# A change to a kernel

A Trainium2 kernel in Tile. Each change is traced through the code before it is run; then its result is given, and at the end why.

## The inputs

From the reference program:

~~~python
D_MODEL = 1024
BATCH = 1
SEQ = 256
DEPTH = 2
GRID_W = 64
CTX_LEN = 256
LN_EPS = 1e-5
HEAD_DIM = 64
N_HEADS_A = D_MODEL // (2 * HEAD_DIM)
V_DIM = 2 * HEAD_DIM
QK_W = N_HEADS_A * 2 * HEAD_DIM
V_W = N_HEADS_A * V_DIM
ATTN_OUT = V_W
ATTN_SCALE = HEAD_DIM ** -0.5
Q_BLOCK = 128
ROPE_BASE = 10000.0
ROPE_AXIS_PAIRS = HEAD_DIM // 4
CHUNK = 128
SGU_GROUPS = 4
SGU_W = D_MODEL // 2
SGU_GC = SGU_W // SGU_GROUPS
AB_IN = 2 * QK_W + V_W + 2 * SGU_W
AB_OUT = ATTN_OUT + SGU_W
AB_SPLITS = [QK_W, 2 * QK_W, 2 * QK_W + V_W, 2 * QK_W + V_W + SGU_W]
POOL_WINDOWS = (2, 4, 8, 16)
N_POOL_GROUPS = len(POOL_WINDOWS)
POOL_W = D_MODEL
POOL_GC = POOL_W // N_POOL_GROUPS
P_HEADS = 8
N_KEYS = 128
N_EXPERTS = N_KEYS * N_KEYS
P_TOPK = 16
D_KEY = 256
D_KEY_HALF = D_KEY // 2
PEER_BLOCK = 128
kernel_name = 'hybrid_diffattn_sgu_pool_peer_trunk'
_drawn_inputs = setup_inputs
def setup_inputs(seed: int = 0) -> dict:
    key = jax.random.key(seed)
    ks = jax.random.split(key, 24)
    n_even = (DEPTH + 1) // 2
    n_odd = DEPTH // 2
    beta = (8.0 * DEPTH) ** -0.25
    def nrm(k, shape, s):
        return jax.random.normal(k, shape, jnp.float32) * s
    return {
        'x': nrm(ks[0], (BATCH, SEQ, D_MODEL), 1.0),
        'c': nrm(ks[1], (BATCH, D_MODEL), 1.0),
        'ctx': nrm(ks[2], (BATCH, CTX_LEN, D_MODEL), 1.0),
        'c_ctx': nrm(ks[3], (D_MODEL,), 1.0),
        'ada_w': nrm(ks[4], (DEPTH, D_MODEL, 6 * D_MODEL), 0.5 * D_MODEL ** -0.5),
        'ada_b': nrm(ks[5], (DEPTH, 6 * D_MODEL), 0.02),
        'ln_g': 1.0 + nrm(ks[6], (DEPTH, 2, D_MODEL), 0.05),
        'ln_b': nrm(ks[7], (DEPTH, 2, D_MODEL), 0.02),
        'ab_w_in': nrm(ks[8], (n_even, D_MODEL, AB_IN), D_MODEL ** -0.5),
        'ab_w_out': nrm(ks[9], (n_even, AB_OUT, D_MODEL), beta * AB_OUT ** -0.5),
        'diff_lam': nrm(ks[10], (n_even, 4, HEAD_DIM), 0.1),
        'diff_norm_g': 1.0 + nrm(ks[11], (n_even, V_DIM), 0.05),
        'sgu_ln_g': 1.0 + nrm(ks[12], (n_even, SGU_W), 0.05),
        'sgu_ln_b': nrm(ks[13], (n_even, SGU_W), 0.02),
        'sgu_w': nrm(ks[14], (n_even, SGU_GROUPS, CHUNK, CHUNK), CHUNK ** -0.5),
        'sgu_b': 1.0 + nrm(ks[15], (n_even, SGU_GROUPS, CHUNK), 0.1),
        'pool_w_in': nrm(ks[16], (n_odd, D_MODEL, POOL_W), D_MODEL ** -0.5),
        'pool_w_grp': nrm(ks[17], (n_odd, N_POOL_GROUPS, POOL_GC, POOL_GC), POOL_GC ** -0.5),
        'pool_scale': 1.0 + nrm(ks[18], (n_odd, POOL_W), 0.1),
        'pool_w_out': nrm(ks[19], (n_odd, POOL_W, D_MODEL), beta * POOL_W ** -0.5),
        'peer_wq': nrm(ks[20], (DEPTH, D_MODEL, P_HEADS * D_KEY), D_MODEL ** -0.5),
        'peer_keys': nrm(ks[21], (DEPTH, P_HEADS, 2, N_KEYS, D_KEY_HALF), D_KEY_HALF ** -0.5),
        'peer_u': nrm(ks[22], (DEPTH, N_EXPERTS, D_MODEL), D_MODEL ** -0.5),
        'peer_v': nrm(ks[23], (DEPTH, N_EXPERTS, D_MODEL), beta),
    }
def setup_inputs(seed=0):
    import zlib
    import numpy as np
    out = dict(_drawn_inputs(seed))
    spreads = {}
    factors = {'ada_b': 2.857,
     'diff_lam': 5.657,
     'diff_norm_g': 7.875,
     'sgu_ln_g': 25.37,
     'sgu_ln_b': 48.688,
     'sgu_b': 7.365,
     'pool_scale': 5.159}
    for name, (base, spread) in spreads.items():
        noise = np.random.default_rng([zlib.crc32(name.encode()), seed]).standard_normal(out[name].shape)
        drawn = base * np.exp(spread * noise) if base else spread * noise
        out[name] = __import__('jax').numpy.asarray(drawn.astype(out[name].dtype))
    for name, factor in factors.items():
        out[name] = (out[name] * factor).astype(out[name].dtype)
    return out
~~~

## The kernel

This version passes the check below. Parts that the changes do not touch are left out, as marked.

~~~python
import math
from collections import deque
from contextlib import ExitStack
import numpy as np
import concourse.bass as bass
import concourse.tile as tile
from concourse import mybir
from concourse.masks import make_identity
FT = mybir.dt.float32
FR = mybir.dt.float32r
BF = mybir.dt.bfloat16
I32 = mybir.dt.int32
U32 = mybir.dt.uint32
AF = mybir.ActivationFunctionType
OP = mybir.AluOpType
AX = mybir.AxisListType
PSUM = bass.MemoryType.PSUM
D = 1024
S = 256
NK = 128
ALPHA = 4.0 ** 0.25
EPS = 1e-5
LAM_INIT = 0.8 - 0.6 * math.exp(0.0)
WINDOWS = (2, 4, 8, 16)
class Build:
    def __init__(self, tc, a, out):
# ... lines 27 to 33 stand in the diff
        self.items.append(dict(src=None, run=fn))
    def load(self, it):
        it["raw"] = self.stream.tile([128, 1024], FT, name="raw", bufs=4)
        self.nc.sync.dma_start(it["raw"], it["src"])
    def split(self, it):
# ... lines 39 to 42 left out
        lo = self.stream.tile([128, 1024], FR, name="lo", bufs=3)
        nc.scalar.activation(hi, it["raw"], AF.Copy)
        eng = nc.vector if it["lo"] == "v" else nc.gpsimd
        eng.tensor_sub(lo, it["raw"], hi.bitcast(FT))
        it["hi"], it["lo_t"] = hi, lo
    def work(self, budget):
        while self.bg and budget > 0:
# ... lines 50 to 58 stand in the diff
            it["n"] = n
        state = dict(loaded=0, cut=0)
        def ahead(n):
            while state["cut"] < min(n + 3, len(ws)):
                while state["loaded"] < min(state["cut"] + 4, len(ws)):
# ... lines 64 to 67 left out
        for it in self.items:
            if it["src"] is None:
                it["run"]()
                continue
            ahead(it["n"])
            if it["split"]:
# ... lines 74 to 84 stand in the diff
        mm(out, s[0], m[1], start=False, stop=False)
        mm(out, s[1], m[0], start=False, stop=stop)
    def parts(self, hi, lo, src):
        self.nc.scalar.activation(hi, src, AF.Copy)
        self.nc.vector.tensor_sub(lo, src, hi.bitcast(FT))
    def pt(self):
        return self.psum.tile([128, 512], FT, name="pt", bufs=4)
    def pa(self):
        return self.psum.tile([128, 512], FT, name="pa", bufs=4)
    def rsqrt(self, x, w):
# ... lines 95 to 106 stand in the diff
        w = src.shape[-1]
        st = p.tile([128, 2, 6], FT, name="ln_st", bufs=2)
        mv = p.tile([128, 2], FT, name="ln_mv", bufs=2)
        n = w // 512
        for j in range(n):
            nc.vector.bn_stats(st[:, j], src[:, 512 * j:512 * j + 512])
        nc.vector.bn_aggr(mv, st[:, :n])
        ve = p.tile([128, 1], FT, name="ln_ve", bufs=2)
        nc.vector.tensor_scalar(ve, mv[:, 1:2], EPS, None, op0=OP.add)
        rs = self.rsqrt(ve, 1)
        nc.vector.tensor_scalar(dst, src, mv[:, 0:1], rs, op0=OP.subtract, op1=OP.mult)
    def htiles(self):
        hi = [self.hpool.tile([128, 4, 256], FR, name="h", bufs=4) for _ in range(2)]
        lo = [self.hpool.tile([128, 4, 256], FR, name="h", bufs=4) for _ in range(2)]
# ... lines 121 to 123 left out
    def to_hT(self, pool, xh, sc, bi):
# ... lines 125 to 127 left out
        for nb in range(2):
            s = slice(128 * nb, 128 * nb + 128)
            for q in range(2):
# ... lines 131 to 134 left out
                for k in range(4):
                    kk = 4 * q + k
                    if k % 2:
                        nc.vector.tensor_scalar(full[q][:, k, s], p[:, 128 * k:128 * k + 128], sc[:, kk:kk + 1],
                                                bi[:, kk:kk + 1], op0=OP.mult, op1=OP.add)
                    else:
# ... lines 141 to 162 stand in the diff
        s = self.const.tile([128, 8], FT, name=f"hs{l}{m}")
        t = self.const.tile([128, 8], FT, name=f"hb{l}{m}")
        nc.vector.scalar_tensor_tensor(s, sc, 1.0, g, op0=OP.add, op1=OP.mult)
# ... lines 166 to 172 stand in the diff
                if i == 0:
                    acc[:] = [self.pa() for _ in range(4)]
                for nb in range(2):
                    s = stat(k, nb)
# ... lines 177 to 189 stand in the diff
            elif k == 1:
                st["sum"] = pool.tile([128, 1024], FT, name="aacc", bufs=1)
                nc.gpsimd.tensor_tensor(st["sum"], w, st["acc"], op=OP.add)
                st["acc"] = st["sum"]
            else:
                nc.gpsimd.tensor_tensor(st["acc"], w, st["acc"], op=OP.add)
        def end():
            acc = st["acc"]
            if kind == "col":
                p = self.pt()
                for k in range(8):
# ... lines 201 to 215 stand in the diff
            es.enter_context(tc.manual_schedule())
            self.const = es.enter_context(tc.tile_pool(name="const", bufs=1))
            self.small = es.enter_context(tc.tile_pool(name="small", bufs=1))
            self.hpool = es.enter_context(tc.tile_pool(name="hpool", bufs=1))
            self.stream = es.enter_context(tc.tile_pool(name="stream", bufs=1))
            self.psum = es.enter_context(tc.tile_pool(name="psum", bufs=1, space=PSUM))
            dram = es.enter_context(tc.tile_pool(name="dram", bufs=1, space=bass.MemoryType.DRAM))
            c = self.const
            self.ident = c.tile([128, 128], FT, name="ident")
            make_identity(nc, self.ident)
            self.ones = c.tile([128, 1], FT, name="ones")
# ... lines 227 to 254 left out
    def first(self, es):
        nc, tc, a = self.nc, self.tc, self.a
        st = {}
        px, pg, pt_, pl = ExitStack(), ExitStack(), ExitStack(), ExitStack()
        acc = []
        def start():
            P = st["P"] = px.enter_context(tc.tile_pool(name="first", bufs=1))
            G = st["G"] = pg.enter_context(tc.tile_pool(name="gate", bufs=1))
            st["hc"] = [P.tile([128, 4, 256], FR, name=f"hc{q}") for q in range(4)]
            st["rope"] = P.tile([128, 2, 256], FT, name="rope")
            nc.scalar.dma_start(st["rope"], a["rope"])
            st["perm"] = P.tile([128, 128], FT, name="perm")
# ... lines 267 to 292 left out
            st["cat"] = [P.tile([128, 12, 256], FR, name=f"cat{i}") for i in range(2)]
            st["uT"] = G.tile([128, 4, 256], FT, name="uT")
# ... lines 295 to 304 left out
                        row = st["G"].tile([2, 1024], FT, name="adrow", bufs=1)
# ... lines 306 to 315 left out
        for q in range(4):
            def run(raw, q=q):
# ... lines 318 to 327 left out
                self.parts(hi, lo, x)
                if q == 3:
                    P = st["P"]
# ... lines 331 to 339 stand in the diff
            for j, k in enumerate(ks):
                cs = slice(w * j, w * j + w)
# ... lines 342 to 350 left out
        for t in range(4):
            def run(hi, lo, t=t):
# ... lines 353 to 376 left out
            t = st["G"].tile([128, 4, 128], FT, name="sgt", bufs=2)
            nc.vector.tensor_add(t, p.rearrange("p (g c) -> p g c", g=4), st["sgu_b"].rearrange("p (g c) -> p g c", g=4))
            nc.vector.tensor_mul(t, t, st["uT"][:, :, s])
            self.parts(st["cat"][0][:, 8:12, s], st["cat"][1][:, 8:12, s], t)
        for t in range(4):
            def run(hi, lo, t=t):
                if t % 2 == 0:
                    st["gu"] = self.pa()
                transposed(hi, lo, [(st["gu"][:, 256 * (t % 2):256 * (t % 2) + 256], self.h)])
                if t % 2:
                    nc.scalar.activation(st["uT"][:, t - 1:t + 1], st["gu"].rearrange("p (a b) -> p a b", a=2), AF.Gelu_apprx_tanh)
            def after(t=t):
                ada_step()
                if t == 3:
                    for nb in range(2):
                        spatial(nb)
                    pg.close()
                    T = st["T"] = pt_.enter_context(tc.tile_pool(name="attn", bufs=1))
            self.item(w[n], run, after=after)
# ... lines 396 to 410 stand in the diff
            mx = T.tile([128, 2, 4], FT, name="amx", bufs=3)
            e = []
            q, k = st["q", g], st["k", g]
            for m in range(2):
                ms = slice(64 * m, 64 * m + 64)
# ... lines 416 to 427 left out
        def turn(g, h, nb):
            T = st["T"]
            if nb == 0:
                st["aT", g, h] = [T.tile([128, 4, 256], FR, name=f"aT{i}", bufs=2) for i in range(2)]
            e = st.pop(("e", g, h, nb))
            p = self.pt()
            for b in range(4):
                nc.tensor.transpose(p[:, 128 * b:128 * b + 128], e[:, 128 * b:128 * b + 128], self.ident)
            s = slice(128 * nb, 128 * nb + 128)
            aT = st["aT", g, h]
            self.parts(aT[0][:, :, s], aT[1][:, :, s], p.rearrange("p (a b) -> p a b", a=4))
        def mix(g, h):
            T = st["T"]
            aT = st.pop(("aT", g, h))
            v = st["v", g]
            if h == 0:
                st["sq"] = T.tile([128, 2, 256], FT, name="sq", bufs=2)
                st["og"] = T.tile([128, 2, 256], FT, name="og", bufs=2)
            p = self.pt()
            hs = slice(128 * h, 128 * h + 128)
            for b in range(4):
                self.mm3(p[:, :256], (v[0][:, b, hs], v[1][:, b, hs]), (aT[0][:, b], aT[1][:, b]), b == 0, b == 3)
            nc.scalar.activation(st["sq"][:, h], p[:, :256], AF.Square)
            nc.scalar.activation(st["og"][:, h], p[:, :256], AF.Copy, scale=st["ng8"])
# ... lines 452 to 479 stand in the diff
                    p = self.pa()
                    transposed(hi, lo, [(p[:, :256], self.h), (p[:, 256:], hc)])
                    st["p"] = p
                def after(g=g, t=t):
                    if t == 0:
                        T = st["T"]
                        st["k", g] = [T.tile([128, 2, 512], FR, name=f"kT{i}", bufs=2) for i in range(2)]
                        st["q", g] = [T.tile([128, 2, 256], FR, name=f"qT{i}", bufs=2) for i in range(2)]
                        st["v", g] = [T.tile([128, 4, 256], FR, name=f"v{i}", bufs=2) for i in range(2)]
                    ada_step()
# ... lines 490 to 496 stand in the diff
                    st["p"] = self.pa()
                    transposed(hi, lo, [(st["p"][:, :256], self.h)])
# ... lines 499 to 505 stand in the diff
                    if t == 0:
                        st["pv"] = [self.pa() for _ in range(4)]
                    f = [lambda k: self.h(k, slice(0, 128)), lambda k: self.h(k, slice(128, 256)),
                         lambda k: hc(k, slice(0, 128)), lambda k: hc(k, slice(128, 256))]
                    natural(list(range(4 * t, 4 * t + 4)), 256, hi, lo, [(p[:, :256], x) for p, x in zip(st["pv"], f)])
                    if t == 1:
# ... lines 512 to 558 stand in the diff
        pA, pR, pG, pV = ExitStack(), ExitStack(), ExitStack(), ExitStack()
        acc = []
        def start():
            st["A"] = [pA.enter_context(tc.tile_pool(name="A0", bufs=1)).tile([128, 64, 256], FT, name="A0")]
            st["R"] = pR.enter_context(tc.tile_pool(name="route", bufs=1))
            G = st["G"] = pG.enter_context(tc.tile_pool(name="gmap", bufs=1, side="right"))
            R = st["R"]
            st["topv"] = R.tile([128, 2, 8, 2, 16], FT, name="topv")
            st["topi"] = R.tile([128, 2, 8, 2, 16], U32, name="topi")
            st["best"] = R.tile([128, 2, 8, 16], FT, name="best")
            st["pos"] = R.tile([128, 2, 8, 16], U32, name="pos")
# ... lines 570 to 577 stand in the diff
            for k in range(8):
                cs = slice(128 * k, 128 * k + 128)
# ... lines 580 to 582 left out
            for k in range(8):
                cs = slice(128 * k, 128 * k + 128)
# ... lines 585 to 597 stand in the diff
            for nb in range(2):
                s = slice(128 * nb, 128 * nb + 128)
# ... lines 600 to 618 stand in the diff
            v = st["topv"][:, nb, h]
            cd = st["R"].tile([128, 80], FT, name="cand", bufs=2)
            nc.vector.tensor_scalar(cd[:, 0:16], v[:, 1], v[:, 0, 0:1], None, op0=OP.add)
            nc.vector.tensor_tensor(cd[:, 16:72].rearrange("p (a b) -> p a b", b=8), v[:, 0, 1:8][:, :, None].to_broadcast([128, 7, 8]),
                                    v[:, 1, 0:8][:, None, :].to_broadcast([128, 7, 8]), op=OP.add)
            nc.vector.tensor_scalar(cd[:, 72:80], v[:, 0, 8:16], v[:, 1, 0:1], None, op0=OP.add)
            top16(st["best"][:, nb, h], st["pos"][:, nb, h], cd)
        def decode_a():
            R = st["R"]
            W = [128, 256]
            pos = st["pos"].rearrange("p a b c -> p (a b c)")
# ... lines 630 to 667 left out
        def turn():
            R = st["R"]
# ... lines 670 to 675 left out
            for nb in range(2):
                nc.tensor.transpose(p[:, 128 * nb:128 * nb + 128], st["best"][:, nb].rearrange("p a b -> p (a b)"), self.ident)
            g = R.tile([128, 256], FT, name="gt")
            nc.vector.tensor_copy(g, p[:, :256])
            for i in range(3):
# ... lines 681 to 688 stand in the diff
            def wide(x):
# ... lines 690 to 718 stand in the diff
                    st["p"] = self.pa()
                tile_mm(st["p"][:, 256 * (j % 2):256 * (j % 2) + 256], hi, lo)
            def after(j=j):
# ... lines 722 to 776 stand in the diff
            nc.scalar.dma_start(st["row"], self.growd[l][1].to_broadcast([128, 1024]))
            st["ada"] = deque()
            if l == 0:
                for j, kind in ((0, "col"), (1, "col"), (2, "row"), (3, "col"), (4, "col"), (5, "row")):
                    st["ada"].extend(self.ada(V, 1, j, kind, self.adac[:, 1, j] if kind == "col" else self.growd[1][j // 3]))
        self.hook(middle)
        def gate_tiles(g):
# ... lines 784 to 810 stand in the diff
    def second(self, es):
        nc, tc, a = self.nc, self.tc, self.a
        st = {}
        px = ExitStack()
        z, acc = [], []
        def start():
# ... lines 817 to 823 stand in the diff
            st["xs"] = P.tile([128, 2, 1024], FT, name="xs")
            rows = []
            for x in ("ln_g", "ln_b"):
                r = P.tile([128, 1024], FT, name=x)
                nc.scalar.dma_start(r, a[x][0, 1:2].to_broadcast([128, 1024]))
                rows.append(r)
            for nb in range(2):
                nc.gpsimd.tensor_tensor(st["xs"][:, nb], t[nb], rows[0], op=OP.mult)
                nc.gpsimd.tensor_tensor(st["xs"][:, nb], st["xs"][:, nb], rows[1], op=OP.add)
            st["grow"] = P.tile([128, 1024], FT, name="grow")
# ... lines 834 to 841 left out
        rows = [a["pool_w_in"][128 * k:128 * k + 128] for k in range(8)]
# ... lines 843 to 849 left out
        for nb in range(2):
# ... lines 851 to 866 left out
        for t in range(2):
            def run(hi, lo, t=t):
                for gg in range(2):
# ... lines 870 to 879 left out
                    self.parts(st["y"][0][:, 2 * g:2 * g + 2], st["y"][1][:, 2 * g:2 * g + 2], st["yf"][:, 2 * g:2 * g + 2])
            self.item(a["pool_w_grp"][t], run)
        rows = [a["pool_w_out"][128 * k:128 * k + 128] for k in range(8)]
        def stat(k, nb):
            s = slice(128 * nb, 128 * nb + 128)
# ... lines 885 to 908 stand in the diff
            for x in ("ln_g", "ln_b"):
                r = P.tile([128, 1024], FT, name=x)
                nc.scalar.dma_start(r, a[x][1, 1:2].to_broadcast([128, 1024]))
                rows.append(r)
# ... lines 913 to 917 left out
def _constants():
    pos = np.arange(S)
# ... lines 920 to 922 left out
    rope = np.stack([np.concatenate([cos] * 4), np.concatenate([-sin, sin] * 2)], axis=1)
    perm = np.zeros((128, 128))
# ... lines 925 to 934 left out
    return dict(rope=rope.astype(f), perm=perm.astype(f), pool_m=np.ascontiguousarray(pm).astype(f))
def _layout(i):
# ... lines 937 to 955 left out
    a["diff_norm_g"] = g["diff_norm_g"].reshape(128, 1)
    a["sgu_ln_g"], a["sgu_ln_b"] = g["sgu_ln_g"], g["sgu_ln_b"]
    a["sgu_wT"] = g["sgu_w"][0].transpose(2, 0, 1).reshape(128, 512)
    a["sgu_b"] = g["sgu_b"].reshape(1, 512)
    a["pool_w_in"], a["pool_w_out"] = g["pool_w_in"][0], g["pool_w_out"][0]
# ... lines 961 to 967 stand in the diff
    return {k: c(v) for k, v in a.items()}
def program(nc, arrays):
    a = {}
    for k, v in arrays.items():
        a[k] = nc.dram_tensor("in_" + k, v.shape, mybir.dt.from_np(v.dtype), kind="ExternalInput").ap()
# ... lines 973 to 983 left out
~~~

## The check

Each version is built for the chip and then run in the instruction-level simulator with its race detector on. The run must end, and the outputs must be finite and agree with the reference within bounds. A version can fail by a data race, a semaphore race, a deadlock, NaN or inf, wrong values, a read of memory that it has not written, or a refusal by the build. The simulator fills memory that was never written with NaN and refuses most reads of bytes that still belong to an earlier tile. Tile gives a tile its slot at its first write; tiles of one tag take their slots in the order in which the code first writes them, while other ready work may be reordered; a deadlock over slots is found when the kernel is built.

## Change 1, to the kernel above

~~~diff
--- before.py
+++ after.py
@@ -27,7 +27,7 @@
         self.tc, self.nc, self.a, self.out = tc, tc.nc, a, out
         self.items = []
         self.bg = deque()
-        self.pos = 0
+        self.next = []
     def item(self, src, run, split=True, budget=2.0, lo="v", after=None):
         self.items.append(dict(src=src, run=run, split=split, budget=budget, lo=lo, after=after))
     def hook(self, fn):
@@ -50,9 +50,17 @@
             cost, fn = self.bg.popleft()
             fn()
             budget -= cost
+    def defer(self, fn):
+        self.next.append(fn)
+    def settle(self):
+        fns, self.next = self.next, []
+        for f in fns:
+            f()
     def drain(self):
-        while self.bg:
-            self.bg.popleft()[1]()
+        while self.bg or self.next:
+            if self.bg:
+                self.bg.popleft()[1]()
+            self.settle()
     def run_items(self):
         ws = [it for it in self.items if it["src"] is not None]
         for n, it in enumerate(ws):
@@ -74,11 +82,14 @@
                 it["run"](it["hi"], it["lo_t"])
             else:
                 it["run"](it["raw"])
+            self.settle()
             if it["after"]:
                 it["after"]()
             self.work(it["budget"])
             for k in ("raw", "hi", "lo_t", "run", "after"):
                 it.pop(k, None)
+    def lo_engine(self, t):
+        return "g" if t < 40 or t % 2 else "v"
     def mm3(self, out, s, m, start, stop):
         mm = self.nc.tensor.matmul
         mm(out, s[0], m[0], start=start, stop=False)
@@ -95,12 +106,17 @@
         nc, p = self.nc, self.small
         y = p.tile([128, 16], FT, name="rs_y", bufs=2)[:, :w]
         t = p.tile([128, 16], FT, name="rs_t", bufs=2)[:, :w]
+        r = p.tile([128, 16], FT, name="rs_r", bufs=2)[:, :w]
         nc.vector.tensor_scalar(y.bitcast(I32), x.bitcast(I32), -0.5, 1597463007.0, op0=OP.mult, op1=OP.add)
-        for _ in range(3):
-            nc.vector.tensor_mul(t, y, y)
-            nc.vector.tensor_mul(t, t, x)
-            nc.vector.tensor_scalar(t, t, -0.5, 1.5, op0=OP.mult, op1=OP.add)
-            nc.vector.tensor_mul(y, y, t)
+        nc.vector.tensor_mul(r, y, y)
+        nc.vector.tensor_mul(r, r, x)
+        nc.vector.tensor_scalar(t, r, 0.375, -1.25, op0=OP.mult, op1=OP.add)
+        nc.vector.tensor_mul(t, t, r)
+        nc.vector.scalar_tensor_tensor(y, t, 1.875, y, op0=OP.add, op1=OP.mult)
+        nc.vector.tensor_mul(r, y, y)
+        nc.vector.tensor_mul(r, r, x)
+        nc.vector.tensor_scalar(r, r, -0.5, 1.5, op0=OP.mult, op1=OP.add)
+        nc.vector.tensor_mul(y, y, r)
         return y
     def norm(self, dst, src):
         nc, p = self.nc, self.small
@@ -141,22 +157,22 @@
                         nc.scalar.activation(full[q][:, k, s], p[:, 128 * k:128 * k + 128], AF.Identity,
                                              scale=sc[:, kk:kk + 1], bias=bi[:, kk:kk + 1])
                 self.parts(self.hhi[q][:, :, s], self.hlo[q][:, :, s], full[q][:, :, s])
-    def resid_norm(self, pool, acc, res, alpha, grow):
-        nc = self.nc
-        xh = []
+    def resid_norm(self, acc, res, grow, ts, xs):
+        nc, p = self.nc, self.small
+        sm = p.tile([128, 2], FT, name="n_sm", bufs=2)
+        va = p.tile([128, 2], FT, name="n_va", bufs=2)
         for nb in range(2):
-            t = pool.tile([128, 1024], FT, name="rt", bufs=2)
+            t = ts[nb]
             for c in range(2):
                 s = slice(512 * c, 512 * c + 512)
                 nc.vector.tensor_mul(t[:, s], acc[2 * nb + c], grow[:, s])
-            if alpha is None:
-                nc.vector.tensor_add(t, t, res[:, nb])
-            else:
-                nc.vector.scalar_tensor_tensor(t, res[:, nb], alpha, t, op0=OP.mult, op1=OP.add)
-            x = pool.tile([128, 1024], FT, name="xh", bufs=2)
-            self.norm(x, t)
-            xh.append(x)
-        return xh
+            nc.vector.scalar_tensor_tensor(t, res[nb], ALPHA, t, op0=OP.mult, op1=OP.add, accum_out=sm[:, nb:nb + 1])
+            nc.vector.tensor_scalar(sm[:, nb:nb + 1], sm[:, nb:nb + 1], -1.0 / D, None, op0=OP.mult)
+            nc.scalar.activation(res[nb], t, AF.Square, bias=sm[:, nb:nb + 1], accum_out=va[:, nb:nb + 1])
+        nc.vector.tensor_scalar(va, va, 1.0 / D, EPS, op0=OP.mult, op1=OP.add)
+        rs = self.rsqrt(va, 2)
+        for nb in range(2):
+            nc.vector.tensor_scalar(xs[nb], ts[nb], sm[:, nb:nb + 1], rs[:, nb:nb + 1], op0=OP.add, op1=OP.mult)
     def hcols(self, l, m, sc, sh):
         nc = self.nc
         g, b = self.lngc[:, l, m], self.lnbc[:, l, m]
@@ -166,7 +182,7 @@
         nc.vector.scalar_tensor_tensor(t, sc, 1.0, b, op0=OP.add, op1=OP.mult)
         nc.vector.tensor_add(t, t, sh)
         return s, t
-    def rowsum_product(self, acc, w_rows, stat, lo="v", budget=2.0, order=None, name=""):
+    def rowsum_product(self, acc, w_rows, stat, lo="v", order=None, after=None):
         ks = order or list(range(len(w_rows)))
         for i, k in enumerate(ks):
             def run(hi, lo_t, i=i, k=k):
@@ -177,13 +193,15 @@
                     for c in range(2):
                         cs = slice(512 * c, 512 * c + 512)
                         self.mm3(acc[2 * nb + c], s, (hi[:, cs], lo_t[:, cs]), i == 0, i == len(ks) - 1)
-            self.item(w_rows[k], run, lo=lo, budget=budget)
+            self.item(w_rows[k], run, lo=lo, after=after)
     def ada(self, pool, l, j, kind, dst):
         nc = self.nc
         st = {}
+        def load(k):
+            w = st["w", k] = pool.tile([128, 1024], FT, name="aw", bufs=3)
+            nc.sync.dma_start(w, self.a["ada_w"][l, 128 * k:128 * k + 128, 1024 * j:1024 * j + 1024])
         def step(k):
-            w = pool.tile([128, 1024], FT, name="aw", bufs=3)
-            nc.sync.dma_start(w, self.a["ada_w"][l, 128 * k:128 * k + 128, 1024 * j:1024 * j + 1024])
+            w = st.pop(("w", k))
             nc.scalar.activation(w, w, AF.Copy, scale=self.csil[:, k, 0:1])
             if k == 0:
                 st["acc"] = w
@@ -201,15 +219,22 @@
                     nc.tensor.matmul(p[:, k:k + 1], acc[:, 128 * k:128 * k + 128], self.ones[:, 0:1], start=True, stop=True)
                 nc.vector.tensor_add(dst, p[:, :8], self.adabc[:, l, j])
             else:
-                w = pool.tile([128, 1024], FT, name="aw", bufs=3)
-                nc.sync.dma_start(w[0:1], self.a["ada_b"][l:l + 1, 1024 * j:1024 * j + 1024])
+                w = st["w", 8]
                 for c in range(2):
                     s = slice(512 * c, 512 * c + 512)
                     p = self.pt()
                     nc.tensor.matmul(p[0:1], self.ones[:, 0:1], acc[:, s], start=True, stop=True)
                     nc.vector.tensor_add(w[0:1, s], p[0:1], w[0:1, s])
-                nc.sync.dma_start(dst, w[0:1])
-        return [(0.05, lambda k=k: step(k)) for k in range(8)] + [(1.0, end)]
+                nc.scalar.dma_start(dst, w[0:1])
+        def go(i):
+            if i < 8:
+                load(i)
+            elif kind == "row":
+                w = st["w", 8] = pool.tile([128, 1024], FT, name="aw", bufs=3)
+                nc.sync.dma_start(w[0:1], self.a["ada_b"][l:l + 1, 1024 * j:1024 * j + 1024])
+            if i >= 1:
+                step(i - 1)
+        return [lambda i=i: go(i) for i in range(9)] + [None, None, end]
     def build(self):
         nc, tc, a = self.nc, self.tc, self.a
         with ExitStack() as es:
@@ -331,9 +356,11 @@
                     st["ada"] = deque(self.ada(P, 0, 2, "row", self.growd[0][0]) + self.ada(P, 0, 3, "col", self.adac[:, 0, 3])
                                       + self.ada(P, 0, 4, "col", self.adac[:, 0, 4]) + self.ada(P, 0, 5, "row", self.growd[0][1]))
             self.item(a["xT" if q < 2 else "cT"][q % 2], run, split=False)
-        def ada_step():
-            if st["ada"]:
-                st["ada"].popleft()[1]()
+        def ada_step(n=1):
+            for _ in range(n):
+                f = st["ada"] and st["ada"].popleft()
+                if f:
+                    f()
         def hc(k, s=slice(0, 256)):
             return st["hc"][k // 4][:, k % 4, s], st["hc"][2 + k // 4][:, k % 4, s]
         def natural(ks, w, hi, lo, outs):
@@ -396,15 +423,17 @@
             n += 1
         def rope(dst, h, p):
             T = st["T"]
-            raw = T.tile([128, 256], FT, name="rp", bufs=2)
+            raw = T.tile([128, 256], FT, name="rp", bufs=3)
             nc.scalar.activation(raw, p, AF.Copy)
-            pp = self.pt()
-            nc.tensor.matmul(pp[:, :256], st["perm"], raw, start=True, stop=True)
-            t = T.tile([128, 256], FT, name="rt1", bufs=2)
-            nc.vector.tensor_mul(t, pp[:, :256], st["rope"][:, 1])
-            nc.vector.tensor_mul(raw, raw, st["rope"][:, 0])
-            nc.vector.tensor_add(t, t, raw)
-            self.parts(dst[0][:, h, :256], dst[1][:, h, :256], t)
+            def rest():
+                pp = self.pt()
+                nc.tensor.matmul(pp[:, :256], st["perm"], raw, start=True, stop=True)
+                t = T.tile([128, 256], FT, name="rt1", bufs=2)
+                nc.gpsimd.tensor_tensor(raw, raw, st["rope"][:, 0], op=OP.mult)
+                nc.vector.tensor_mul(t, pp[:, :256], st["rope"][:, 1])
+                nc.vector.tensor_add(t, t, raw)
+                self.parts(dst[0][:, h, :256], dst[1][:, h, :256], t)
+            self.defer(rest)
         def scores(g, h, nb):
             T = st["T"]
             s = slice(128 * nb, 128 * nb + 128)
@@ -452,28 +481,39 @@
         def rms(g):
             T = st["T"]
             p = self.pt()
+            sq, o = st["sq"], st["og"]
             for h in range(2):
                 for nb in range(2):
-                    nc.tensor.matmul(p[:, 2 * h + nb:2 * h + nb + 1], st["sq"][:, h, 128 * nb:128 * nb + 128], self.ones,
+                    nc.tensor.matmul(p[:, 2 * h + nb:2 * h + nb + 1], sq[:, h, 128 * nb:128 * nb + 128], self.ones,
                                      start=True, stop=True)
             ms = T.tile([128, 4], FT, name="ms", bufs=2)
             nc.vector.tensor_scalar(ms, p[:, :4], 1.0 / 128, EPS, op0=OP.mult, op1=OP.add)
             rs = self.rsqrt(ms, 4)
-            p = self.pt()
-            for j in range(4):
-                nc.tensor.transpose(p[:, 128 * j:128 * j + 128], rs[:, j:j + 1].to_broadcast([128, 128]), self.ident)
-            o = st["og"]
-            nc.vector.tensor_mul(o, o, p.rearrange("p (a b) -> p a b", a=2))
-            self.parts(st["cat"][0][:, 2 * g:2 * g + 2], st["cat"][1][:, 2 * g:2 * g + 2], o)
-        def heads(g):
-            def sc(h, nb):
-                return 3.0, lambda: scores(g, h, nb)
-            def tu(h, nb):
-                return 0.8, lambda: turn(g, h, nb)
-            def mi(h):
-                return 0.2, lambda: mix(g, h)
-            return [sc(0, 0), sc(0, 1), tu(0, 0), sc(1, 0), tu(0, 1), sc(1, 1), mi(0), tu(1, 0), tu(1, 1), mi(1),
-                    (2.0, lambda: rms(g))]
+            def rest():
+                p = self.pt()
+                for j in range(4):
+                    nc.tensor.transpose(p[:, 128 * j:128 * j + 128], rs[:, j:j + 1].to_broadcast([128, 128]), self.ident)
+                nc.vector.tensor_mul(o, o, p.rearrange("p (a b) -> p a b", a=2))
+                self.parts(st["cat"][0][:, 2 * g:2 * g + 2], st["cat"][1][:, 2 * g:2 * g + 2], o)
+            self.defer(rest)
+        def unit(u):
+            if 2 <= u < 18:
+                g, r = divmod(u - 2, 4)
+                turn(g, r // 2, r % 2)
+            if u >= 4 and u % 2 == 0:
+                g, r = divmod(u - 4, 4)
+                mix(g, r // 2)
+            if u >= 7 and u % 4 == 3:
+                rms((u - 7) // 4)
+            if u < 16:
+                g, r = divmod(u, 4)
+                scores(g, r // 2, r % 2)
+        def units(n=1):
+            for _ in range(n):
+                if st["unit"] < 20:
+                    unit(st["unit"])
+                    st["unit"] += 1
+        st["unit"] = 0
         for g in range(4):
             for t in range(2):
                 def run(hi, lo, t=t):
@@ -490,7 +530,9 @@
                     k = st["k", g]
                     rope(k, t, st["p"][:, :256])
                     self.parts(k[0][:, t, 256:], k[1][:, t, 256:], st["p"][:, 256:])
-                self.item(w[n], run, after=after, budget=4.0)
+                    if g:
+                        units()
+                self.item(w[n], run, after=after)
                 n += 1
             for t in range(2):
                 def run(hi, lo):
@@ -499,7 +541,7 @@
                 def after(g=g, t=t):
                     ada_step()
                     rope(st["q", g], t, st["p"][:, :256])
-                self.item(w[n], run, after=after, budget=2.0)
+                self.item(w[n], run, after=after)
                 n += 1
             for t in range(2):
                 def run(hi, lo, t=t, g=g):
@@ -512,47 +554,47 @@
                         v = st["v", g]
                         for b in range(4):
                             self.parts(v[0][:, b], v[1][:, b], st["pv"][b][:, :256])
-                        self.bg.extend(heads(g))
-                self.item(w[n], run, after=ada_step, budget=4.0)
+                def after(g=g):
+                    ada_step()
+                    if g:
+                        units()
+                self.item(w[n], run, after=after)
                 n += 1
         def columns():
-            while st["ada"]:
-                st["ada"].popleft()[1]()
             st["hs"], st["hb"] = self.hcols(0, 0, self.adac[:, 0, 4], self.adac[:, 0, 3])
-        self.hook(columns)
+        st["cols"] = columns
         rows = [a["ab_w_out"][128 * k:128 * k + 128] for k in range(12)]
         def stat(k, nb):
-            if k == 6:
-                self.drain()
+            if k == 5 and nb == 0:
+                st["cols"]()
+            if k == 6 and nb == 0:
+                while st["unit"] < 20:
+                    units()
+                    self.settle()
             s = slice(128 * nb, 128 * nb + 128)
             return st["cat"][0][:, k, s], st["cat"][1][:, k, s]
-        self.rowsum_product(acc, rows, stat, order=[8, 9, 10, 11, 0, 1, 2, 3, 4, 5, 6, 7], budget=5.0)
+        self.rowsum_product(acc, rows, stat, order=[8, 9, 10, 11, 0, 1, 2, 3, 4, 5, 6, 7],
+                            after=lambda: (ada_step(), units()))
         def finish():
-            self.drain()
             pt_.close()
             L = pl.enter_context(tc.tile_pool(name="late", bufs=1))
-            res = L.tile([128, 2, 1024], FT, name="res")
-            nc.scalar.dma_start(res, a["x"].rearrange("(b p) d -> p b d", p=128))
+            res = [L.tile([128, 1024], FT, name=f"res{i}") for i in range(2)]
+            for nb in range(2):
+                nc.scalar.dma_start(res[nb], a["x"][128 * nb:128 * nb + 128])
             grow = L.tile([128, 1024], FT, name="grow")
             nc.scalar.dma_start(grow, self.growd[0][0].to_broadcast([128, 1024]))
-            xh = self.resid_norm(L, acc, res, ALPHA, grow)
-            self.to_hT(L, xh, st["hs"], st["hb"])
-            self.spill(L, xh, 0)
+            self.mixed(L, acc, res, grow, 0, st["hs"], st["hb"])
             pl.close()
             px.close()
         self.hook(finish)
-    def spill(self, L, xh, l):
-        nc, a = self.nc, self.a
-        rows = []
-        for x in ("ln_g", "ln_b"):
-            r = L.tile([128, 1024], FT, name="s" + x)
-            nc.scalar.dma_start(r, a[x][l, 0:1].to_broadcast([128, 1024]))
-            rows.append(r)
+    def mixed(self, L, acc, res, grow, l, hs, hb):
+        nc = self.nc
+        ts = [L.tile([128, 1024], FT, name=f"rt{i}") for i in range(2)]
+        xh = [L.tile([128, 1024], FT, name=f"xh{i}") for i in range(2)]
+        self.resid_norm(acc, res, grow, ts, xh)
+        self.to_hT(L, xh, hs, hb)
         for nb in range(2):
-            nc.gpsimd.tensor_tensor(xh[nb], xh[nb], rows[0], op=OP.mult)
-            nc.gpsimd.tensor_tensor(xh[nb], xh[nb], rows[1], op=OP.add)
-            nc.gpsimd.tensor_scalar(xh[nb], xh[nb], ALPHA, 0.0, op0=OP.mult, op1=OP.add)
-            nc.gpsimd.dma_start(self.xhd[l][nb], xh[nb])
+            nc.scalar.dma_start(self.xhd[l][nb], xh[nb])
     def peer(self, es, l):
         nc, tc, a = self.nc, self.tc, self.a
         st = {}
@@ -570,8 +612,7 @@
             st["i1d"] = G.tile([128, 256, 2], BF, name="i1d")
             st["i2d"] = G.tile([128, 256, 2], BF, name="i2d")
             st["gd"] = [G.tile([128, 256, 2], BF, name=f"gd{i}") for i in range(3)]
-            st["chunks"] = 0
-            st["done"] = 0
+            st.update(chunks=0, done=0, ch=0, hot=[], maps=[])
         self.hook(start)
         def tile_mm(out, hi, lo):
             mm = nc.tensor.matmul
@@ -585,13 +626,9 @@
                 mm(out, lo[:, cs], self.h(k)[0], start=False, stop=k == 7)
         def query(h, p):
             R = st["R"]
-            q = [R.tile([128, 2, 256], FR, name=f"q{i}", bufs=1) for i in range(2)]
+            q = [R.tile([128, 2, 256], FR, name=f"q{i}", bufs=2) for i in range(2)]
             self.parts(q[0], q[1], p.rearrange("p (a b) -> p a b", a=2))
-            kr = R.tile([128, 2, 128], FT, name="kr", bufs=1)
-            nc.scalar.dma_start(kr, a["keysT"][l, h])
-            ks = [R.tile([128, 2, 128], FR, name=f"ks{i}", bufs=1) for i in range(2)]
-            self.parts(ks[0], ks[1], kr)
-            st["q", h] = q, ks
+            st["q", h] = q, [x[:, h] for x in st["keys"]]
         def score(h):
             q, ks = st.pop(("q", h))
             p = self.pt()
@@ -600,19 +637,21 @@
                 for x in range(2):
                     c = 256 * nb + 128 * x
                     self.mm3(p[:, c:c + 128], (q[0][:, x, s], q[1][:, x, s]), (ks[0][:, x], ks[1][:, x]), True, True)
-            sc = st["R"].tile([128, 2, 2, 128], FT, name="sc", bufs=2)
+            sc = st["R"].tile([128, 2, 2, 128], FT, name="sc", bufs=9)
             nc.scalar.activation(sc, p.rearrange("p (a b c) -> p a b c", a=2, b=2), AF.Copy)
             st["s", h] = sc
+            for nb in range(2):
+                self.bg.append((1.3, lambda nb=nb: top(h, nb, 0)))
+                self.bg.append((1.3, lambda nb=nb: top(h, nb, 1)))
+                self.bg.append((1.1, lambda nb=nb: pairs(h, nb)))
         def top16(v, i, src):
             nc.vector.max(v[:, 0:8], src)
             nc.vector.max_index(i[:, 0:8], v[:, 0:8], src)
             nc.vector.match_replace(src, v[:, 0:8], src, -3.0e38)
             nc.vector.max(v[:, 8:16], src)
             nc.vector.max_index(i[:, 8:16], v[:, 8:16], src)
-        def top(h, nb):
-            sc = st["s", h]
-            for x in range(2):
-                top16(st["topv"][:, nb, h, x], st["topi"][:, nb, h, x], sc[:, nb, x])
+        def top(h, nb, x):
+            top16(st["topv"][:, nb, h, x], st["topi"][:, nb, h, x], st["s", h][:, nb, x])
         def pairs(h, nb):
             if nb:
                 st.pop(("s", h))
@@ -681,8 +720,8 @@
                 nc.vector.tensor_copy(st["gd"][i], g[:, :, None].to_broadcast([128, 256, 2]))
                 if i < 2:
                     nc.vector.tensor_sub(g, g, st["gd"][i][:, :, 0])
-        def gate_map(ch):
-            R, A = st["G"], st["A"]
+        def one_hots(ch):
+            G = st["G"]
             ns = slice(4 * ch, 4 * ch + 4)
             shape = [128, 4, 64, 2]
             io = self.iota.rearrange("p (a b) -> p a b", b=2)[:, None].to_broadcast(shape)
@@ -690,29 +729,42 @@
                 return x[:, ns][:, :, None, :].to_broadcast(shape)
             def v4(x):
                 return x.rearrange("p n (a b) -> p n a b", b=2)
-            e2 = R.tile([128, 4, 128], BF, name="e2", bufs=2)
-            e1 = R.tile([128, 4, 128], BF, name="e1", bufs=2)
+            e2 = G.tile([128, 4, 128], BF, name="e2", bufs=2)
+            e1 = G.tile([128, 4, 128], BF, name="e1", bufs=2)
             nc.vector.tensor_tensor(v4(e2), io, wide(st["i2d"]), op=OP.is_equal)
             nc.vector.tensor_tensor(v4(e1), io, wide(st["i1d"]), op=OP.is_equal)
             m = []
             for i in range(3):
-                x = R.tile([128, 4, 128], BF, name=f"m{i}", bufs=2)
+                x = G.tile([128, 4, 128], BF, name=f"m{i}", bufs=2)
                 nc.vector.tensor_tensor(v4(x), v4(e1), wide(st["gd"][i]), op=OP.mult)
                 m.append(x)
+            return ch, e2, m
+        def map_product(ch, e2, m):
             p = self.pt()
             for j in range(4):
                 for i in range(3):
                     nc.tensor.matmul(p[:, 128 * j:128 * j + 128], e2[:, j], m[i][:, j], start=i == 0, stop=i == 2)
+            return ch, p
+        def apply_map(ch, p):
+            ns = slice(4 * ch, 4 * ch + 4)
             d = st["done"]
             pv = p.rearrange("p (n i) -> p i n", n=4)
             for i in range(2):
-                x, y = A[i][:, :, ns], pv[:, 64 * i:64 * i + 64]
+                x, y = st["A"][i][:, :, ns], pv[:, 64 * i:64 * i + 64]
                 e = min(max(d - 64 * i, 0), 64)
                 if e:
                     nc.vector.tensor_tensor(x[:, :e], x[:, :e], y[:, :e], op=OP.mult)
                 if e < 64:
                     nc.scalar.activation(x[:, e:], y[:, e:], AF.Copy)
             st["chunks"] = ch + 1
+        for j in range(2):
+            def run(raw, j=j):
+                x = raw.rearrange("p (h c k) -> p h c k", h=4, c=2)
+                hs = slice(4 * j, 4 * j + 4)
+                if j == 0:
+                    st["keys"] = [st["R"].tile([128, 8, 2, 128], FR, name=f"keys{i}") for i in range(2)]
+                self.parts(st["keys"][0][:, hs], st["keys"][1][:, hs], x)
+            self.item(a["keysT"][l, j], run, split=False)
         for j in range(16):
             def run(hi, lo, j=j):
                 if j % 2 == 0:
@@ -722,55 +774,58 @@
                 if j % 2:
                     h = j // 2
                     query(h, st["p"])
-                    self.bg.append((0.0, lambda: None))
-                    st["todo"] = [(0.7, lambda: score(h))] + [(2.6, lambda nb=nb: top(h, nb)) for nb in range(2)] + \
-                                 [(1.3, lambda nb=nb: pairs(h, nb)) for nb in range(2)]
-                elif j:
-                    pass
-            def late(j=j):
-                if j % 2 == 0 and j:
-                    self.bg.extend(st.pop("todo"))
-            self.item(a["wq"][l, j], run, after=lambda f=after, g=late: (g(), f()), budget=3.0, lo="g")
+                    self.defer(lambda: score(h))
+            self.item(a["wq"][l, j], run, after=after, budget=2.4, lo="g")
         def opened():
             pR.close()
             st["A"].append(pA.enter_context(tc.tile_pool(name="A1", bufs=1)).tile([128, 64, 256], FT, name="A1"))
         def routed():
-            self.bg.extend(st.pop("todo"))
             self.bg.append((2.0, decode_a))
             for nb in range(2):
                 for g in range(2):
                     for x in range(2):
                         self.bg.append((3.5, lambda nb=nb, x=x, g=g: lookup(nb, x, g)))
-            self.bg.append((1.0, gates))
-            self.bg.append((2.0, turn))
+            self.bg.append((1.5, gates))
+            self.bg.append((0.0, lambda: self.defer(turn)))
+            self.bg.append((9.0, lambda: None))
             self.bg.append((0.0, opened))
-            for ch in range(64):
-                self.bg.append((2.5, lambda ch=ch: gate_map(ch)))
+        def evacuate(t, p):
+            A, g = st["A"][t // 64], 4 * st["chunks"]
+            i = t % 64
+            pv = p.rearrange("p (a b) -> p a b", a=2)
+            if g:
+                x = st["G"].tile([128, 512], FT, name="gl", bufs=2)[:, :2 * g].rearrange("p (a b) -> p a b", a=2)
+                nc.scalar.activation(x, pv[:, :, :g], AF.Gelu_apprx_tanh)
+                nc.vector.tensor_mul(A[:, i - 1:i + 1, :g], A[:, i - 1:i + 1, :g], x)
+            if g < 256:
+                nc.scalar.activation(A[:, i - 1:i + 1, g:], pv[:, :, g:], AF.Gelu_apprx_tanh)
+            st["done"] = t + 1
+        def gate_step():
+            if st["maps"]:
+                apply_map(*st["maps"].pop(0))
+            if st["hot"]:
+                st["maps"].append(map_product(*st["hot"].pop(0)))
+            if st["ch"] < 64:
+                st["hot"].append(one_hots(st["ch"]))
+                st["ch"] += 1
         for t in range(128):
             def run(hi, lo, t=t):
-                if t == 0:
-                    st["first"] = True
                 if t % 2 == 0:
-                    st["p"] = self.pa()
+                    st["pp"], st["p"] = st.get("p"), self.pa()
                 tile_mm(st["p"][:, 256 * (t % 2):256 * (t % 2) + 256], hi, lo)
+                if t % 2 == 0 and t:
+                    evacuate(t - 1, st["pp"])
             def after(t=t):
                 if t == 0:
                     routed()
-                if t % 2 == 0:
-                    return
-                A, p, g = st["A"][t // 64], st["p"], 4 * st["chunks"]
-                i = t % 64
-                pv = p.rearrange("p (a b) -> p a b", a=2)
-                if g:
-                    x = st["G"].tile([128, 512], FT, name="gl", bufs=2)[:, :2 * g].rearrange("p (a b) -> p a b", a=2)
-                    nc.scalar.activation(x, pv[:, :, :g], AF.Gelu_apprx_tanh)
-                    nc.vector.tensor_mul(A[:, i - 1:i + 1, :g], A[:, i - 1:i + 1, :g], x)
-                if g < 256:
-                    nc.scalar.activation(A[:, i - 1:i + 1, g:], pv[:, :, g:], AF.Gelu_apprx_tanh)
-                st["done"] = t + 1
-            self.item(a["uT"][l, t], run, after=after, budget=2.6, lo="g" if t % 3 == 0 else "v")
+                if len(st["A"]) == 2:
+                    gate_step()
+            self.item(a["uT"][l, t], run, after=after, budget=2.4, lo=self.lo_engine(t))
         def middle():
             self.drain()
+            evacuate(127, st["p"])
+            while st["ch"] < 64 or st["hot"] or st["maps"]:
+                gate_step()
             pG.close()
             V = st["V"] = pV.enter_context(tc.tile_pool(name="vphase", bufs=1, side="right"))
             st["row"] = V.tile([128, 1024], FT, name="row", bufs=1)
@@ -784,27 +839,35 @@
             w = [self.hpool.tile([128, 4, 256], FR, name="h", bufs=4) for _ in range(2)]
             self.parts(w[0], w[1], st["A"][g // 16][:, 4 * (g % 16):4 * (g % 16) + 4])
             st["w", g] = w
+        def residual(i):
+            V = st["V"]
+            if i == 0:
+                st["xa"] = [V.tile([128, 1024], FT, name="aw", bufs=3) for _ in range(2)]
+                for nb in range(2):
+                    nc.scalar.dma_start(st["xa"][nb], self.xhd[l][nb])
+                return
+            x, op, tag = (("ln_g", OP.mult, "aw"), ("ln_b", OP.add, "aacc"))[i - 1]
+            row = V.tile([128, 1024], FT, name=tag, bufs=3 if tag == "aw" else 1)
+            nc.scalar.dma_start(row, a[x][l, 0:1].to_broadcast([128, 1024]))
+            for nb in range(2):
+                nc.gpsimd.tensor_tensor(st["xa"][nb], st["xa"][nb], row, op=op)
         def stat(k, nb):
             g = k // 4
             if k == 0 and nb == 0:
                 gate_tiles(0)
             if k % 4 == 1 and nb == 0 and g + 1 < 32:
                 gate_tiles(g + 1)
-            if nb == 0 and st["ada"] and k >= 4:
-                st["ada"].popleft()[1]()
+            f = nb == 0 and k >= 2 and st["ada"] and st["ada"].popleft()
+            if f:
+                f()
+            if nb == 0 and k in (90, 96, 102):
+                residual((k - 90) // 6)
             s = slice(128 * nb, 128 * nb + 128)
             return st["w", g][0][:, k % 4, s], st["w", g][1][:, k % 4, s]
         rows = [a["peer_v"][l, 128 * t:128 * t + 128] for t in range(128)]
         self.rowsum_product(acc, rows, stat)
         def finish():
-            while st["ada"]:
-                st["ada"].popleft()[1]()
-            V = st["V"]
-            xa = []
-            for nb in range(2):
-                x = V.tile([128, 1024], FT, name="aw", bufs=3)
-                nc.scalar.dma_start(x, self.xhd[l][nb])
-                xa.append(x)
+            V, xa = st["V"], st["xa"]
             ts = [V.tile([128, 1024], FT, name="aw", bufs=3), V.tile([128, 1024], FT, name="aacc", bufs=1)]
             self.peer_out = acc, xa, st["row"], ts, pV, pA
         self.hook(finish)
@@ -817,7 +880,8 @@
             pacc, xa, row, ts, pV, pA = self.peer_out
             hs, hb = self.hcols(0, 1, self.adac[:, 1, 1], self.adac[:, 1, 0])
             st["h1"] = self.hcols(1, 0, self.adac[:, 1, 4], self.adac[:, 1, 3])
-            t = self.mid_norm(pacc, xa, row, ts)
+            t = ts
+            self.resid_norm(pacc, xa, row, ts, ts)
             pA.close()
             P = st["P"] = px.enter_context(tc.tile_pool(name="second", bufs=1))
             self.to_hT(P, t, hs, hb)
@@ -885,24 +949,14 @@
             return st["y"][0][:, k, s], st["y"][1][:, k, s]
         self.rowsum_product(acc, rows, stat)
         def finish():
-            xh = self.resid_norm(st["P"], acc, st["xs"], ALPHA, st["grow"])
-            self.to_hT(st["P"], xh, *st["h1"])
-            self.spill(st["P"], xh, 1)
+            self.mixed(st["P"], acc, [st["xs"][:, nb] for nb in range(2)], st["grow"], 1, *st["h1"])
             px.close()
         self.hook(finish)
-    def mid_norm(self, acc, xa, row, ts):
-        nc = self.nc
-        for nb, t in enumerate(ts):
-            for c in range(2):
-                s = slice(512 * c, 512 * c + 512)
-                nc.vector.tensor_mul(t[:, s], acc[2 * nb + c], row[:, s])
-            nc.vector.tensor_add(t, t, xa[nb])
-            self.norm(t, t)
-        return ts
     def last(self):
         nc, tc, a = self.nc, self.tc, self.a
         acc, xa, row, ts, pV, pA = self.peer_out
-        t = self.mid_norm(acc, xa, row, ts)
+        t = ts
+        self.resid_norm(acc, xa, row, ts, ts)
         pA.close()
         with tc.tile_pool(name="last", bufs=1) as P:
             rows = []
@@ -961,7 +1015,7 @@
     a["pool_w_grp"] = g["pool_w_grp"][0].reshape(2, 2, 2, 128, 256).transpose(0, 3, 1, 2, 4).reshape(2, 128, 1024)
     a["pool_scalec"] = cols(g["pool_scale"][0])
     a["wq"] = np.stack([tr(g["peer_wq"][l], 0, 16) for l in range(2)])
-    a["keysT"] = g["peer_keys"].transpose(0, 1, 4, 2, 3)
+    a["keysT"] = g["peer_keys"].reshape(2, 2, 4, 2, 128, 128).transpose(0, 1, 5, 2, 3, 4).reshape(2, 2, 128, 1024)
     a["uT"] = g["peer_u"].reshape(2, 128, 128, 8, 128).transpose(0, 1, 4, 3, 2).reshape(2, 128, 128, 1024)
     a["peer_v"] = g["peer_v"]
     a.update(_constants())
~~~

### Trace

1. Hunks in order.
- `self.next`, `defer`, `settle`; `drain` also settles; `run_items` settles after each run and before `after`.
- `lo_engine(t)` picks gpsimd or vector.
- `rsqrt`: new tag rs_r, one cubic step and one Newton step.
- `resid_norm`: accum outputs n_sm and n_va; Square written into `res`.
- `rowsum_product` takes `after`.
- `ada`: loads one step ahead (aw, 3 slots); the list becomes `[9 go] + [None, None, end]`.
- `ada_step(n=1)`; rope rp 3 slots, half deferred; `rms` half deferred; `unit`/`units` replace `heads`.
- `columns` no longer empties `st["ada"]`; it is called from `stat`. `finish` no longer drains; `mixed` replaces `spill`.
- peer: `keys` tiles, q bufs 2, sc bufs 9, split `top`, gate pipeline, late `evacuate`, `residual`, `finish` without an ada drain.
- second and last use `resid_norm`; new `keysT` layout.

2. `rsqrt`. With r = x·y², t = 0.375r - 1.25, then t·r, then (t + 1.875)·y. That is y(15 - 10r + 3r²)/8, the third-order step. The Newton step follows. The r, t and y tiles are each written before being read.

3. `resid_norm`. sm becomes -sum/D, Square with bias sm gives (t - mean)², and va/D + EPS goes to `rsqrt`. xs = (t + sm)·rs. Is ALPHA counted twice? `spill` used to multiply by ALPHA; `mixed` stores bare xh, and `residual` applies ln_g and ln_b only. ALPHA enters once. In second, `xs` is t·ln_g + ln_b, also bare.

4. aw slots late in the peer phase. xa0 and xa1 take two, the ln_g row the third. ts[0] is the next aw and can take the row's slot once its gpsimd readers finish. The ln_b row uses aacc; ts[1] is the next aacc. No wait points backwards.

5. Keys. peer_keys per layer is (8, 2, 128 n, 128 k). Reshape to (2, 2, 4, 2, n, k) and transpose (0,1,5,2,3,4) give partition k with free (h, c, n), total 1024. `x[:, h]` is [128, 2, 128], as `score` expects. Both halves are written by two items before wq item 1 calls `query`. The layout holds.

6. Routing order. At wq j=15 `after` defers score(7); it settles after uT run 0, and only then does `after` call `routed`. So the top and pairs entries of head 7 precede `decode_a`. sc has 9 slots for 8 heads. Can `opened` close route before `turn`? gates costs 1.5, leaving 0.9; the defer entry costs 0; the 9.0 entry ends that item. The next item's settle runs `turn`, then work pops `opened`. That order is right, also under `drain`.

7. Is A1 there before evacuate(65)? There are 48 top/pairs entries at about two per item from wq j=2. They end near t=10; decode, eight lookups, gates and `opened` take about a dozen more items. A1 opens near t=25. From there over 100 gate steps cover 64 chunks plus two stages, and `middle` finishes any rest. `evacuate(127, st["p"])` precedes that loop, and `done` is then 128. The route pool grows by about 31 KiB; its full total cannot be formed, because the lookup tiles are left out.

8. Attention units. In g=1 the four `units` run u=0..3, in g=2 u=4..7, in g=3 u=8..11. v for g=2 is written in the run of its second v item, after u=6 has done mix(0,1), so the two v slots suffice. In the output product u=12 follows i=0, u=15 follows i=3 and u=19 follows i=7; the deferred half of rms(3) settles after run i=8. k=6 is i=10, so cat rows 6 and 7 exist. rms(2) settles after i=4, before k=4 at i=8. All cat reads come after their writes.

9. The ada queue in `first`. `ada` returns 9 + 2 + 1 = 12 entries. `st["ada"]` holds j = 2, 3, 4, 5: 48 entries. Entry 11 is the end of j=2, 23 of j=3, 35 of j=4, 47 of j=5. Each `ada_step()` pops one; a None also uses up a call. Before the change 36 entries were followed by an explicit `while st["ada"]` in `columns`; that loop is gone.

10. Count the calls. Input weights give AB_IN·1024/(128·1024) = 32 items: 4 SGU v, 4 SGU u, and per g two k, two q and two v. Printed calls: 4 for u, 24 for the g loop, 12 through `after=lambda: (ada_step(), units())`. That is 40. The four SGU v items sit in left-out lines; one call each makes 44. No printed call passes n above 1.

11. Is `columns` early enough? It runs at k=5, i=9, after 28 + 9 = 37 printed calls, at least 36. So adac[:, 0, 3] and adac[:, 0, 4] are both written, even with no call from the SGU v items.

12. Does j=5 finish? With 44 calls entries 0..43 are popped. Entry 44 is go(8); 45 and 46 are None; 47 is `end`. Those four remain. `finish` neither steps nor empties the queue; it closes `pt_`, runs `mixed`, then closes `pl` and `px`. `peer` has its own `st`, so nothing picks up the remainder. The write `nc.scalar.dma_start(dst, w[0:1])` with dst = `self.growd[0][1]` is never issued. Only eight calls among the four hidden SGU v items would rescue it.

13. Who reads it? Peer layer 0 `middle` issues `nc.scalar.dma_start(st["row"], self.growd[l][1].to_broadcast([128, 1024]))` with l = 0. That is a DRAM tile with no writer. If such a read went through, `row` would be NaN and would pass through `resid_norm` into the outputs.

14. The peer queue for comparison: 6·12 = 72 entries, one per k from k=2, so the last is popped at k=73, before `residual` at 90. Layer 1's queue is an empty deque. That removed drain costs nothing.

15. Weighing. The missing end of ada j=5 follows from counts and holds on every schedule, save for the hidden SGU v calls. The row gate of layer 0 is read without ever being written, and the read itself comes before any NaN in the output. The forecast is a read of unwritten memory.

Verdict before the run: it reads memory that it has not written, or goes out of bounds (chance of passing: 17 in 100).

### Result

The version produced NaN or inf.

~~~text
NonfiniteError: grow01_99 has 131072 nan elements, 100%
~~~

## Trying a fix

Step 12 found it. The 131072 NaN elements are 128·1024, the broadcast read of `self.growd[0][1]` into `row`; `grow01_99` is likely that tile. Emptying the queue in `finish`, before `px` closes, runs j=5's `end` whatever the left-out calls pop.

~~~diff
--- before.py
+++ after.py
@@ -577,4 +577,6 @@
                             after=lambda: (ada_step(), units()))
         def finish():
+            while st["ada"]:
+                ada_step()
             pt_.close()
             L = pl.enter_context(tc.tile_pool(name="late", bufs=1))
~~~

The last entries, likely `go(8)`, two None and `end`, now run while pool P is open, so the row is written before `middle` reads it. They reuse the `aw`, `aacc` and `pt` tags and add no space; `acc` holds the four `pa` slots, which `end` does not need. The remaining risk is a second fault later in the peer phases that the NaN stopped the run from reaching. Chance of passing: 83 in 100.

The patched version deadlocked.

~~~text
DeadlockException: Deadlock detected!
Tile raw_3030 (needed by I-3031, InstDMACopy from kernel.py::37) is waiting for a slot of tag 'raw' (without tag= or offset=, a tile's tag is its name) of pool 'stream' (bufs=4); all of that tag's slots are held by raw_2913, raw_2955, raw_2985, raw_3012.
If the tiles on a line above must be live at the same time, raise bufs= for their tag or give some of them another tag.
  line 1037, in kernel: program(nc, arrays)
  line 1030, in program: with tile.TileContext(nc) as tc:
~~~

### A second try, on top of the first

The first cause stands; the patch fell short by emptying the queue too late. `go(8)` in `finish` issues `nc.sync.dma_start(w[0:1], ...)`. The product's last item has likely already put the load of raw_3030 (wq item 2) on the sync queue. The four slots are likely held by the two `keysT` items, whose `split=False` frees a slot only in their run, and wq items 0 and 1. Those runs follow `finish`, whose `end` waits for the row queued behind raw_3030: a cycle. The row must be loaded earlier. Likely 32 entries are popped before the product and 16 remain. `ada_step(2)` per product item pops them by i=7, with `go(8)` at i=6. The 28 printed calls alone would leave 20, done by i=9. The late loop goes.

~~~diff
--- before.py
+++ after.py
@@ -575,8 +575,6 @@
             return st["cat"][0][:, k, s], st["cat"][1][:, k, s]
         self.rowsum_product(acc, rows, stat, order=[8, 9, 10, 11, 0, 1, 2, 3, 4, 5, 6, 7],
-                            after=lambda: (ada_step(), units()))
+                            after=lambda: (ada_step(2), units()))
         def finish():
-            while st["ada"]:
-                ada_step()
             pt_.close()
             L = pl.enter_context(tc.tile_pool(name="late", bufs=1))
~~~

All sync loads of the queue now precede the load of wq item 2, so nothing in `finish` waits behind it. `columns` at i=9 still finds both `adac` columns written. Two steps in a row keep the `aw` order: `go(k)` reuses the slot of `w` k-3, whose last reader was issued in `go(k-1)` at the latest. No tile is added. A remaining risk is a fault in the later phases that the NaN hid. Chance of passing: 85 in 100.

The patched version passed the check.

The pass confirms that the queue is emptied in time; it fixes no count for the left-out SGU v items, whose calls the try guessed, and the patched version was not run on a chip. It cures the fault, giving up the even pace of one entry per product item.

## Why change 1 failed

The rule comes from the code: every entry of `st["ada"]` must be popped before its result is read. The loop `while st["ada"]` in `columns` protected the row gate before. The first try's deadlock adds a second rule: a load that a hook waits for must not stand behind a sync load whose slot only a later item frees. Without the repair a chip would scale the PEER output by stale DRAM bytes.

The trace in hindsight. The cause was reached; the symptom forecast, a read of unwritten memory, was reported instead as NaN in the row read. Steps 9 to 13 decided it. Steps 10 and 12 rested on a guess, "one call each makes 44", about left-out lines; with no call there, eight entries remain instead of four. The pass does not say which count holds.

Step 7 is off in "A1 opens near t=25": by the printed costs, the top and pairs entries end at t=9, decode and the first lookup pop at t=10, the lookups end at t=17, `gates` pops at t=18 and `opened` at t=19. Its conclusion stands. The patched version shares the routing, pool and aw-slot doubts of steps 4 to 8, and its pass settles them for the simulator.

To carry over. Before emptying it late instead, check which loads already stand ahead on the same queue.
